# A change to a kernel

A Trainium2 kernel in raw Bass. Each change is traced through the code before it is run; then its result is given, and at the end why.

## The inputs

From the reference program:

~~~python
D_MODEL = 1024
BATCH = 1
SEQ = 512
DEPTH = 2
MEM_LEN = 256
BRANCH_WIDTH = D_MODEL // 2
N_BRANCH = 4
RWKV_HEAD_DIM = 64
RWKV_HEADS = BRANCH_WIDTH // RWKV_HEAD_DIM
RWKV_LORA = 64
RWKV_GN_EPS = 64e-5
MLA_NOPE = 64
MLA_ROPE = 32
MLA_V = 64
MLA_HEADS = BRANCH_WIDTH // MLA_V
MLA_Q_LORA = 3 * D_MODEL // 8
MLA_KV_LORA = D_MODEL // 4
ROPE_THETA = 10000.0
Q_BLOCK = 128
CONV_KERNEL = 31
XATTN_HEADS = 4
XATTN_HEAD_DIM = BRANCH_WIDTH // XATTN_HEADS
DEEPNORM_ALPHA = (2.0 * DEPTH) ** 0.25
DEEPNORM_BETA = (8.0 * DEPTH) ** -0.25
LN_EPS = 1e-5
RMS_EPS = 1e-6
MASK_VALUE = -1e30
RWKV_SHIFT_COLS = 3 * BRANCH_WIDTH + 2 * RWKV_LORA
SPLIT_SIZES = (
    RWKV_SHIFT_COLS, BRANCH_WIDTH,
    MLA_Q_LORA, MLA_KV_LORA, MLA_ROPE, BRANCH_WIDTH,
    2 * BRANCH_WIDTH, BRANCH_WIDTH,
    BRANCH_WIDTH, BRANCH_WIDTH,
    N_BRANCH * D_MODEL,
)
SPLIT_POINTS = tuple(int(s) for s in np.cumsum(SPLIT_SIZES)[:-1])
IN_COLS = int(sum(SPLIT_SIZES))
GRID_W = 64
def setup_inputs(seed=0):
    out = dict(first_inputs(seed))
    for name, value in second_inputs(seed + 1).items():
        if name != "x":
            out[name + "_2"] = value
    return out
def setup_inputs(seed=0):
    import zlib
    import numpy as np
    out = dict(_drawn_inputs(seed))
    spreads = {}
    factors = {'mem': 6.332,
     'b_gate': 8.0,
     'rwkv_w2': 8.0,
     'rwkv_a0': 8.0,
     'rwkv_a2': 2.762,
     'rwkv_k_k': 8.0,
     'rwkv_k_a': 8.0,
     'rwkv_lnx_g': 8.0,
     'rwkv_lnx_b': 8.0,
     'mla_q_norm': 8.0,
     'mla_w_uq': 5.014,
     'mla_kv_norm': 8.0,
     'mla_w_ukv': 3.745,
     'conv_b': 8.0,
     'conv_ln_g': 8.0,
     'conv_ln_b': 8.0,
     'xattn_w_mem_kv': 6.093,
     'ctx_2': 2.781,
     'b_ada_2': 2.886,
     'g_mix_2': 5.601,
     'g_ffn_2': 3.141,
     'q_gain_2': 8.0,
     'k_gain_2': 8.0,
     'pool_scale_2': 6.845}
    for name, (base, spread) in spreads.items():
        noise = np.random.default_rng([zlib.crc32(name.encode()), seed]).standard_normal(out[name].shape)
        drawn = base * np.exp(spread * noise) if base else spread * noise
        out[name] = __import__('jax').numpy.asarray(drawn.astype(out[name].dtype))
    for name, factor in factors.items():
        out[name] = (out[name] * factor).astype(out[name].dtype)
    return out
~~~

## The kernel

This version passes the check below. Parts that the changes do not touch are left out, as marked.

~~~python
from contextlib import ExitStack
import numpy as np
import concourse.bass as bass
from concourse import mybir
from concourse.alu_op_type import AluOpType as ALU
F32 = mybir.dt.float32
I32 = mybir.dt.int32
F32R = mybir.dt.float32r
ACT = mybir.ActivationFunctionType
AX_X = mybir.AxisListType.X
P = 128
T = 512
D = 1024
DK = D // P
# ... lines 15 to 17 left out
LAYERS = 2
MEM = 256
CTX = 256
HD = 64
# ... lines 22 to 111 left out
def build(nc, A):
    with ExitStack() as ctx:
        def sb(name, shape, dt=F32):
            return ctx.enter_context(nc.sbuf_tensor(name, shape, dt))
# ... lines 116 to 121 left out
        constants = nc.alloc_semaphore("second_constants")
        PS = ctx.enter_context(nc.psum_tensor("ps", [P, 8, 512], F32))
        turn = [0]
        def stage():
            turn[0] += 1
            return Names(pools[turn[0] % 2]), pools[(turn[0] + 1) % 2]
# ... lines 128 to 135 left out
def clear(sp, sems):
    for s in sems:
        sp.sem_clear(s)
def attention(nc, stage, PS, ident, causal, heads, dv, rows, blocks, query, key, value, nkeys, scale, out,
              probs, probsT, small, part):
    S, other = stage()
# ... lines 142 to 144 left out
    def turns(q):
        return (nkeys[q] + 511) // 512
    before = [0]
# ... lines 148 to 157 left out
    with nc.Block() as block:
        @block.sync
        def _(sp):
            clear(sp, other)
        @block.tensor
        def _(pe):
# ... lines 164 to 172 left out
            def turn(i):
# ... lines 174 to 203 left out
        def _(act):
            for i, (h, q) in enumerate(units):
                act.wait_ge(S("negmax"), i + 1)
                if i >= nbuf:
                    act.wait_ge(S("turned"), before[i - nbuf + 1])
                nc.scalar.activation(probs[i % nbuf][:, 0:nkeys[q]], scores(i, q), ACT.Exp, scale=scale, bias=stats[:, 1, i:i + 1],
                                     accum_out=stats[:, 2, i:i + 1]).then_inc(S("probs"), 1)
                if i >= 2 and (i - 2) % blocks == blocks - 1:
                    finish(act, (i - 2) // blocks)
            finish(act, heads - 1)
# ... lines 214 to 266 left out
def first(nc, ctx, A, PS, XH, XL, WR, mods, stage, loaded):
    def sb(name, shape, dt=F32):
        return ctx.enter_context(nc.sbuf_tensor(name, shape, dt))
# ... lines 270 to 276 left out
    BR = sb("BR", [P, NB * WT, T])
    X = sb("X", [P, 48 * T])
    def C(name, n=1, k=0):
        a = CCOL[name] + k
        return cst[:, a:a + n]
    def par_col(name, k=0):
        a = PCOL[name] + k
        return par[:, a:a + 1]
    def XT(i, n=1, w=T):
        return X[:, i * T:(i + n) * T] if n == 1 else X[:, i * T:i * T + n * w].rearrange("p (n t) -> p n t", n=n)
    ident = C("ident", P)
    S, other = stage()
    with nc.Block() as block:
        @block.sync
        def _(sp):
            for k in range(0, DK, 2):
                sp.dma_start(X[:, (4 + k) * T:(6 + k) * T], A["xT"][:, k * T:(k + 2) * T]).then_inc(S(f"x_in{k}"), 16)
                if k == 0:
                    sp.dma_start(cst[:, :], A["cst1"]).then_inc(loaded, 16)
                    sp.dma_start(X[64:96, 0:T].bitcast(I32), A["pos"].partition_broadcast(32)).then_inc(loaded, 16)
            sp.wait_ge(loaded, 32)
        @block.vector
        def _(dve):
# ... lines 300 to 309 left out
            pos, ang, turns, cosr = (X[64:96, i * T:(i + 1) * T] for i in range(4))
# ... lines 311 to 332 left out
        def _(act):
            for k in range(DK):
                act.wait_ge(S(f"x_in{k // 2 * 2}"), 16)
                nc.scalar.activation(XH[:, k, :], XT(4 + k), ACT.Copy).then_inc(S("x_hi"), 1)
            act.wait_ge(S("angles"), 1)
            nc.scalar.activation(rope[64:96, 0, :], X[64:96, 3 * T:4 * T], ACT.Sin).then_inc(S("sines"), 1)
            nc.scalar.activation(rope[64:96, 1, :], X[64:96, T:2 * T], ACT.Sin).then_inc(S("sines"), 1)
        @block.gpsimd
        def _(pool):
            for k in range(DK):
                pool.wait_ge(S("x_hi"), k + 1)
                nc.gpsimd.tensor_tensor(XL[:, k, :], XT(4 + k), xh[:, k, :], ALU.subtract).then_inc(S("x_lo"), 1)
    with nc.Fori(0, LAYERS) as layer:
        stream = Stream(WR, lambda n: A["w1"][bass.ds(layer, 1), n, :, :].rearrange("l p c -> p (l c)"), SPLIT1)
        def gemm(pe, bank, n, rhs, done, m=P, base=0, wait_bank=None):
# ... lines 348 to 364 left out
        S, other = stage()
        with nc.Block() as block:
            @block.sync
            def _(sp):
                clear(sp, other)
                sp.dma_start(par[:, :], A["par1"][bass.ds(layer, 1), :, :].rearrange("l p c -> p (l c)")).then_inc(S("par"), 16)
                stream.send(sp, n0 + RW_TILES + RING - 1)
                sp.wait_ge(S("par"), 16)
            @block.tensor
            def _(pe):
                for t in range(RW_TILES):
                    if t >= 4:
                        pe.wait_ge(S("evicted"), t - 3)
                    gemm3(pe, t % 4, n0 + t, XH, XL, S("product"))
            @block.scalar
            def _(act):
                stream.hi(nc, act, n0 + PARTS)
                for t in range(RW_TILES):
                    act.wait_ge(S("product"), t + 1)
                    nc.scalar.activation(praw[:, t, 1:T + 1], PS[:, t % 4, :], ACT.Copy).then_inc(S("evicted"), 1)
                    stream.hi(nc, act, n0 + min(t + 3, RW_TILES + 1))
            @block.gpsimd
            def _(pool):
                stream.lo(nc, pool, n0 + RW_TILES + 1)
# ... lines 389 to 407 left out
        BT, KT = BR[:, 8:12, :], BR[:, 12:16, :]
        S, other = stage()
        with nc.Block() as block:
            @block.sync
            def _(sp):
                clear(sp, other)
# ... lines 414 to 424 left out
                    nc.tensor.matmul(PS[:, c, :], C("head_ones", P), TMP[:, c, :], start=True, stop=True).then_inc(S("knorm2"), 1)
# ... lines 426 to 428 left out
                    nc.tensor.matmul(PS[:, 4 + c, :], C("head_ones", P), TMP[:, c, :], start=True, stop=True).then_inc(S("bonus_sum"), 1)
# ... lines 430 to 504 left out
        VF = M[:, 8:12, :]
        TB, TK, TV = XT(12, 4), XT(16, 4), XT(4, 4)
# ... lines 507 to 513 left out
        S, other = stage()
        with nc.Block() as block:
            @block.sync
            def _(sp):
                clear(sp, other)
            @block.tensor
            def _(pe):
                for i in range(12):
                    src = (BT, KT, VF)[i // 4]
                    if i >= 4:
                        pe.wait_ge(S("tok"), i - 3)
                    for c in range(4):
                        mm = nc.tensor.transpose(PS[:, i % 4, c * P:(c + 1) * P], src[:, c, (i % 4) * P:(i % 4 + 1) * P], ident)
                    mm.then_inc(S("turned"), 1)
            @block.scalar
            def _(act):
                for i in range(12):
                    act.wait_ge(S("turned"), i + 1)
                    dst = (TB, TK, TV)[i // 4]
                    nc.scalar.activation(dst[:, i % 4, :], PS[:, i % 4, :], ACT.Copy).then_inc(S("tok"), 1)
            @block.vector
            def _(dve):
                nc.vector.tensor_copy(PC, PP[:, :, :, 64]).then_inc(S("pc"), 1)
                nc.vector.memset(XT(24), 0.0).then_inc(S("pc"), 1)
                nc.vector.memset(ZS, 0.0).then_inc(S("pc"), 1)
                dve.wait_ge(S("turned"), 12)
                nc.vector.memset(US, 0.0).then_inc(S("pc"), 1)
# ... lines 541 to 562 left out
        S, other = stage()
        with nc.Block() as block:
            @block.sync
            def _(sp):
                clear(sp, other)
# ... lines 568 to 745 left out
        QL, QN = XT(4, 5), XT(9, 5)
        SQ, KP, RST = XT(14, 5), XT(19), XT(20, 2)
        KPR, ROT = XT(22), XT(23, 2)
        QH, KH, VV = XT(30, 8), XT(38, 8), XT(26, 4)
        pe_rows = slice(64, 96)
        S, other = stage()
        with nc.Block() as block:
            @block.sync
            def _(sp):
                clear(sp, other)
                stream.send(sp, n0 + 11 + RING - 1)
            @block.tensor
            def _(pe):
                for c in range(4):
                    nc.tensor.matmul(PS[:, 4 + c, :], C("head_ones", P), YY[:, c, :], start=True, stop=True).then_inc(S("rwkv_sum"), 1)
# ... lines 761 to 764 left out
                            nc.tensor.matmul(PS[:, 4 + c, :], C("head_ones", P), YSQ[:, c, :], start=True, stop=True).then_inc(S("rwkv_sumsq"), 1)
# ... lines 766 to 770 left out
                nc.tensor.matmul(PS[64:96, 6, :], cst[64:96, CCOL["swap"]:CCOL["swap"] + 32], KP[pe_rows, :], start=True, stop=True).then_inc(S("swapped"), 1)
                for t in range(5):
                    pe.wait_ge(S("sq"), t + 1)
                    pe.wait_ge(S("evicted"), t + 1)
                    bank = 0 if t < 3 else 1
# ... lines 776 to 795 left out
                    nc.tensor.matmul(PS[pe_rows, 6 + h % 2, :], cst[64:96, CCOL["swap"]:CCOL["swap"] + 32], QH[pe_rows, h, :],
                                     start=True, stop=True).then_inc(S("q_swapped"), 1)
# ... lines 798 to 861 left out
            def _(dve):
# ... lines 863 to 872 left out
                cos, sin = rope[pe_rows, 0, :], rope[pe_rows, 1, :]
# ... lines 874 to 895 left out
            def _(pool):
                stream.lo(nc, pool, n0 + 6)
                pool.wait_ge(S("kp_rot"), 1)
                pool.wait_ge(S("rwkv_branch"), 4)
                for h in range(8):
                    nc.gpsimd.tensor_copy(KH[pe_rows, h, :], KPR[pe_rows, :]).then_inc(S("kp_copied"), 1)
                pool.wait_ge(S("kp_copied"), 8)
                stream.lo(nc, pool, n0 + 11 + 1)
        attention(nc, stage, PS, ident, C("causal", P), heads=8, dv=64, rows=96, blocks=4,
                  query=lambda h: QH[0:96, h, :], key=lambda h: KH[0:96, h, :],
                  value=lambda h, kb: VV[:, kb, h * 64:(h + 1) * 64], nkeys=[128, 256, 384, 512],
                  scale=96.0 ** -0.5, out=lambda h: BR[64 * (h % 2):64 * (h % 2) + 64, 4 + h // 2, :],
# ... lines 908 to 911 left out
        QX, KX, VX = XT(22, 4), X[:, 26 * T:28 * T].rearrange("p (h t) -> p h t", h=4), XT(28, 2)
        memT = XT(44, 8, MEM)
        GNOW, GLATER = XT(30, 4), XT(34, 8)
        S, other = stage()
        with nc.Block() as block:
            @block.sync
            def _(sp):
                clear(sp, other)
                sp.dma_start(X[:, 44 * T:48 * T], A["memT"]).then_inc(S("mem"), 16)
                stream.send(sp, ng + 16 + RING - 1)
                sp.wait_ge(S("mem"), 16)
            @block.tensor
            def _(pe):
# ... lines 925 to 958 left out
                for c in range(4):
                    pe.wait_ge(S("sq"), c + 1)
                    mm = nc.tensor.matmul(PS[:, 1, :], C("ones", P), SQ[:, c, :], start=(c == 0), stop=(c == 3))
                mm.then_inc(S("sumsq"), 1)
            @block.scalar
            def _(act):
# ... lines 965 to 970 left out
                for t in range(10):
# ... lines 972 to 976 left out
                    dst, src = ((QX[:, t, :], PS[:, 4 + t % 4, :]) if t < 4 else (KX[:, t - 4, :], PS[:, 4 + t % 4, 0:MEM]) if t < 8
                                else (VX[:, t - 8, :], PS[:, 2 + t - 8, :]))
                    a.activation(dst, src, ACT.Copy).then_inc(S("evicted"), 1)
# ... lines 980 to 986 left out
                for c in range(4):
                    act.wait_ge(S("centred"), c + 1)
                    a.activation(SQ[:, c, :], Y0[:, c, :], ACT.Square).then_inc(S("sq"), 1)
                act.wait_ge(S("sumsq"), 1)
                a.activation(RST, PS[:, 1, :], ACT.Ln, scale=1.0 / W, bias=C("eps", 1, 2)).then_inc(S("log"), 1)
                act.wait_ge(S("log"), 1)
                a.activation(RST, RST, ACT.Exp, scale=-0.5).then_inc(S("rstd"), 1)
                for c in range(4):
                    act.wait_ge(S("normed"), c + 1)
                    a.activation(BR[:, 8 + c, :], Y0[:, c, :], ACT.Silu, scale=par_col("cln_g", c), bias=par_col("cln_b", c)).then_inc(S("branch"), 1)
            @block.vector
            def _(dve):
# ... lines 999 to 1017 left out
                for c in range(4):
                    v.scalar_tensor_tensor(out=Y0[:, c, :], in0=PS[:, 0, :], scalar=-1.0 / W, in1=ACC[:, c, :], op0=ALU.mult, op1=ALU.add).then_inc(S("centred"), 1)
                dve.wait_ge(S("rstd"), 1)
                dve.wait_ge(S("centred"), 4)
                for c in range(4):
                    dve.wait_ge(S("sq"), c + 1)
                    v.tensor_tensor(Y0[:, c, :], Y0[:, c, :], RST, ALU.mult).then_inc(S("normed"), 1)
            @block.gpsimd
            def _(pool):
                stream.lo(nc, pool, ng + 2)
                for t in range(16):
                    if t < 8:
                        pool.wait_ge(S("silu"), t + 1)
                        nc.gpsimd.tensor_tensor(BR[:, t, :], BR[:, t, :], GNOW[:, t % 4, :], ALU.mult).then_inc(S("gated"), 1)
                    stream.lo(nc, pool, ng + min(t + 3, 16 + 1))
        attention(nc, stage, PS, ident, None, heads=4, dv=128, rows=128, blocks=4,
                  query=lambda h: QX[:, h, :], key=lambda h: KX[:, h, :],
                  value=lambda h, kb: VX[:, kb, h * P:(h + 1) * P], nkeys=[256] * 4,
                  scale=128.0 ** -0.5, out=lambda h: BR[:, 12 + h, :],
                  probs=[XT(0), XT(1), XT(2)], probsT=[XT(4, 4), XT(8, 4)], small=XT(14), part=lambda h: 0)
        n0 = FIRST["merge"]
        MG = XT(12, 8)
# ... lines 1040 to 1046 left out
        S, other = stage()
        with nc.Block() as block:
            @block.sync
            def _(sp):
                clear(sp, other)
                for c in range(2):
                    sp.dma_start(CB[:, c, :], A["cond"][c].partition_broadcast(P)).then_inc(S("cond"), 16)
                for t in range(48):
                    stream.send(sp, n0 + t + RING)
                    if t >= 4:
                        sp.wait_ge(S("ada"), 2 * (t - 3))
                    sp.dma_start(rows_of(t), A["ada"][bass.ds(layer, 1), t, :, :].rearrange("l p c -> p (l c)")).then_inc(S(f"rows{t % 4}"), 16)
            @block.tensor
            def _(pe):
                for m in range(8):
                    for n in range(4):
# ... lines 1063 to 1068 left out
                        bank = 4 + i % 4
# ... lines 1070 to 1085 left out
            def _(act):
                stream.hi(nc, act, gate_chunk(1) + 1)
                act.wait_ge(S("cond"), 32)
                nc.scalar.activation(CB, CB, ACT.Silu).then_inc(S("silu_c"), 1)
                for i in range(32):
                    act.wait_ge(S("gate_product"), i + 1)
                    if i >= 4:
                        act.wait_ge(S("weighted"), i - 3)
                    nc.scalar.activation(XT(i % 4), PS[:, i % 4, :], ACT.Sigmoid, bias=par_col("b_gate", 8 * (i % 4) + i // 4)).then_inc(S("gate"), 1)
                    stream.hi(nc, act, min(gate_chunk(i + 2) + 1, n0 + 48))
            @block.vector
            def _(dve):
                v = nc.vector
                for i in range(32):
# ... lines 1100 to 1102 left out
                    dst = MG[:, m, :] if n == 0 else XT(8 + i % 4)
                    if i >= 4 and n:
                        dve.wait_ge(S("merged"), 3 * m - 3 + n)
                    v.tensor_tensor(dst, PS[:, 4 + i % 4, :], XT(i % 4), ALU.mult).then_inc(S("weighted"), 1)
                    if n:
# ... lines 1108 to 1110 left out
                        v.tensor_tensor(MG[:, m, :], MG[:, m, :], XT(8 + i % 4), ALU.add).then_inc(S("merged"), 1)
                    if i == 0:
                        dve.wait_ge(S("silu_c"), 1)
                    for t in range(48 * i // 32, 48 * (i + 1) // 32):
                        dve.wait_ge(S(f"rows{t % 4}"), 16 * (t // 4 + 1))
                        for c in range(2):
                            if 2 * t + c:
                                dve.wait_ge(S("ada"), 2 * t + c)
                            v.tensor_tensor_reduce(PROD, rows_of(t), CB[:, c, :], 1.0, 0.0, ALU.mult, ALU.add, AD[:, t, c:c + 1]).then_inc(S("ada"), 1)
                dve.wait_ge(S("ada"), 96)
                v.tensor_copy(mods[:, bass.ds(layer, 1), :].rearrange("p l m -> p (l m)"), X[:, 4 * T:4 * T + 96]).then_inc(S("mods"), 1)
            @block.gpsimd
            def _(pool):
                stream.lo(nc, pool, gate_chunk(1) + 1)
                for t in range(8):
                    nc.gpsimd.tensor_tensor(BR[:, 8 + t, :], BR[:, 8 + t, :], GLATER[:, t, :], ALU.mult).then_inc(S("gated"), 1)
                    if t == 3:
                        stream.lo(nc, pool, gate_chunk(2) + 1)
                stream.lo(nc, pool, n0 + 48)
        n0 = FIRST["out"]
        RR, SQ, RST = XT(0, 8), XT(8, 8), XT(16)
        S, other = stage()
        with nc.Block() as block:
            @block.sync
            def _(sp):
                clear(sp, other)
                stream.send(sp, n0 + 8)
            @block.tensor
            def _(pe):
# ... lines 1140 to 1147 left out
                for t in range(8):
                    pe.wait_ge(S("sq"), t + 1)
                    mm = nc.tensor.matmul(PS[:, 5, :], C("ones", P), SQ[:, t, :], start=(t == 0), stop=(t == 7))
                mm.then_inc(S("sumsq"), 1)
            @block.scalar
            def _(act):
                a = nc.scalar
                for t in range(8):
                    act.wait_ge(S("centred"), t + 1)
                    a.activation(SQ[:, t, :], RR[:, t, :], ACT.Square).then_inc(S("sq"), 1)
                act.wait_ge(S("sumsq"), 1)
                a.activation(RST, PS[:, 5, :], ACT.Ln, scale=1.0 / D, bias=C("eps", 1, 2)).then_inc(S("log"), 1)
                act.wait_ge(S("log"), 1)
                a.activation(RST, RST, ACT.Exp, scale=-0.5).then_inc(S("rstd"), 1)
                for t in range(8):
                    act.wait_ge(S("normed"), t + 1)
                    a.activation(SQ[:, t, :], RR[:, t, :], ACT.Identity, scale=par_col("ln_g", t), bias=par_col("ln_b", t)).then_inc(S("x_new"), 1)
            @block.gpsimd
            def _(pool):
                for t in range(0, 6, 2):
                    pool.wait_ge(S("x_high"), t + 1)
                    nc.gpsimd.tensor_tensor(XL[:, t, :], SQ[:, t, :], xh[:, t, :], ALU.subtract).then_inc(S("x_low_pool"), 1)
            @block.vector
            def _(dve):
                v = nc.vector
                for t in range(8):
                    dve.wait_ge(S("product"), t + 1)
                    v.scalar_tensor_tensor(out=RR[:, t, :], in0=xh[:, t, :], scalar=DEEP_ALPHA, in1=PS[:, t % 4, :], op0=ALU.mult, op1=ALU.add).then_inc(S("residual_high"), 1)
                    dve.wait_ge(S("residual_high"), t + 1)
                    v.scalar_tensor_tensor(out=RR[:, t, :], in0=XL[:, t, :].bitcast(F32), scalar=DEEP_ALPHA, in1=RR[:, t, :], op0=ALU.mult, op1=ALU.add).then_inc(S("residual"), 1)
                dve.wait_ge(S("sum"), 1)
                for t in range(8):
                    v.scalar_tensor_tensor(out=RR[:, t, :], in0=PS[:, 4, :], scalar=-1.0 / D, in1=RR[:, t, :], op0=ALU.mult, op1=ALU.add).then_inc(S("centred"), 1)
                dve.wait_ge(S("rstd"), 1)
                for t in range(8):
                    dve.wait_ge(S("sq"), t + 1)
                    v.tensor_tensor(RR[:, t, :], RR[:, t, :], RST, ALU.mult).then_inc(S("normed"), 1)
# ... lines 1185 to 1194 left out
        S, other = stage()
        with nc.Block() as block:
            @block.sync
            def _(sp):
                clear(sp, other)
                clear(sp, WR[3])
                clear(sp, WR[4:])
CKV = CTX + T
# ... lines 1203 to 1207 left out
for _name, _n in (("g_mix", 8), ("g_ffn", 8), ("b_ada", 48), ("q_gain", 1), ("k_gain", 1), ("pool_scale", 2),
# ... lines 1209 to 1214 left out
for _name, _n in (("ident", 128), ("head_ones", 128), ("ones", 128), ("swap", 128), ("eps", 1), ("cos", T), ("sin", T), ("cs64", 256),
                  ("count_x", 2 * T), ("count_c", 2 * CTX)):
# ... lines 1217 to 1227 left out
def second(nc, ctx, A, PS, XH, XL, WR, mods, stage, constants, stored):
    def sb(name, shape, dt=F32):
        return ctx.enter_context(nc.sbuf_tensor(name, shape, dt))
    cst = sb("cst2", [P, NCST2])
    par = sb("par2", [P, NPAR2])
    cT = sb("cT", [P, DK, CTX])
    mod = sb("mod", [P, 48, 2])
    gain = sb("gain", [P, 2, 8, 2])
    xT = sb("xT", [P, DK, T])
    def C(name, n=1, k=0):
        a = CCOL2[name] + k
        return cst[:, a:a + n]
    def par_col(name, k=0, n=1):
        a = PCOL2[name] + k
        return par[:, a:a + n]
    def tiles_of(X, i, n=1, w=T):
        a = X[:, i * T:i * T + n * w]
        return a if n == 1 else a.rearrange("p (n t) -> p n t", n=n)
    ident = C("ident", P)
    eps = C("eps")
    early = CCOL2["cos"]
    SH1, SC1, GA1, SH2, SC2, GA2 = (8 * i for i in range(6))
    S, other = stage()
    with nc.Block() as block:
        @block.sync
# ... lines 1253 to 1260 stand in the diff
            for t in range(0, DK, 2):
                nc.vector.tensor_tensor(xT[:, t:t + 2, :], XH[:, t:t + 2, :].bitcast(F32), XL[:, t:t + 2, :].bitcast(F32), ALU.add).then_inc(S("x_whole"), 1)
    for layer in range(LAYERS):
        update = layer < LAYERS - 1
        stream = Stream(WR, lambda n: A["w2"][layer, n, :, :], list(range(NCHUNK2)))
        used = WR[4]
        room = ExitStack()
        mixed = room.enter_context(nc.sbuf_tensor(f"mixed{layer}", [P, 12 * T], F32))
        lower = ExitStack()
        Y = lower.enter_context(nc.sbuf_tensor(f"tiles{layer}", [P, 32 * T], F32))
        above = ExitStack()
        HC, HCL = (above.enter_context(nc.sbuf_tensor(f"context_{part}{layer}", [P, DK, CTX], F32R))[:, :, :] for part in ("high", "low"))
        def XT(i, n=1, w=T):
            return tiles_of(Y, i, n, w)
        streams = [dict(name="x", n=T, src=xT, h=XH, l=XL, k=0, bank=0), dict(name="c", n=CTX, src=cT, h=HC, l=HCL, k=1, bank=4)]
        def mark(n, first):
            return used if n and first else None
        def gemm(pe, n, outs, ready=None):
            stream.wait_split(pe, n)
            for i, (ps, high, low, done) in enumerate(outs):
                for k in range(DK):
                    if ready is not None:
# ... lines 1283 to 1286 left out
        S, other = stage()
        with nc.Block() as block:
            @block.sync
            def _(sp):
                clear(sp, other)
                sp.dma_start(par[:, :], A["par2"][layer]).then_inc(S("par"), 16)
                stream.send(sp, RING)
                sp.wait_ge(S("par"), 16)
            @block.scalar
            def _(act):
                stream.hi(nc, act, PARTS)
            @block.gpsimd
            def _(pool):
                stream.lo(nc, pool, PARTS)
            @block.vector
            def _(dve):
                v = nc.vector
                dve.wait_ge(S("par"), 16)
                v.tensor_tensor(mod[:, :, :], mods[:, layer, :].rearrange("p (m c) -> p m c", m=48),
                                par_col("b_ada", 0, 48)[:, :, None].to_broadcast([P, 48, 2]), ALU.add).then_inc(S("mod"), 1)
                dve.wait_ge(S("mod"), 1)
                for i, (sc, g) in enumerate(((SC1, "g_mix"), (SC2, "g_ffn"))):
                    v.tensor_scalar(gain[:, i, :, :], mod[:, sc:sc + 8, :], 1.0, None, ALU.add).then_inc(S("one_plus"), 1)
                dve.wait_ge(S("one_plus"), 2)
                for i, (sc, g) in enumerate(((SC1, "g_mix"), (SC2, "g_ffn"))):
                    v.tensor_tensor(gain[:, i, :, :], gain[:, i, :, :], par_col(g, 0, 8)[:, :, None].to_broadcast([P, 8, 2]), ALU.mult).then_inc(S("gain"), 1)
        class Norm:
            def __init__(self, S, which, shift, sts, scratch):
                self.S, self.which, self.shift, self.sts = S, which, shift, sts
                self.slots = {"x": tiles_of(scratch, 0, 4), "c": tiles_of(scratch, 4, 4, CTX)}
                self.inverse = {"x": tiles_of(scratch, 6), "c": tiles_of(scratch, 7)[:, 0:CTX]}
            def tensor(self, pe):
                for s in self.sts:
                    nm, n = s["name"], s["n"]
                    for t in range(DK):
                        pe.wait_ge(self.S("sq" + nm), t + 1)
                        nc.tensor.matmul(PS[:, s["bank"], 0:n], C("ones", P), self.slots[nm][:, t % 4, :], start=(t == 0), stop=(t == DK - 1)).then_inc(self.S("summed" + nm), 1)
            def scalar(self, act):
                a, S = nc.scalar, self.S
                for s in self.sts:
                    nm = s["name"]
                    for t in range(DK):
                        if t >= 4:
                            act.wait_ge(S("summed" + nm), t - 3)
                        a.activation(self.slots[nm][:, t % 4, :], s["src"][:, t, :], ACT.Square).then_inc(S("sq" + nm), 1)
                for s in self.sts:
                    nm, n = s["name"], s["n"]
                    act.wait_ge(S("summed" + nm), DK)
                    a.activation(self.inverse[nm], PS[:, s["bank"], 0:n], ACT.Ln, scale=1.0 / D, bias=eps).then_inc(S("log" + nm), 1)
                    act.wait_ge(S("log" + nm), 1)
                    a.activation(self.inverse[nm], self.inverse[nm], ACT.Exp, scale=-0.5).then_inc(S("rstd" + nm), 1)
                for s in self.sts:
                    nm = s["name"]
                    for t in range(DK):
                        act.wait_ge(S("normed" + nm), t + 1)
                        a.activation(s["h"][:, t, :], self.slots[nm][:, t % 4, :], ACT.Identity, bias=mod[:, self.shift + t, s["k"]:s["k"] + 1]).then_inc(S("h" + nm), 1)
            def vector(self, dve):
                S = self.S
                for s in self.sts:
                    nm = s["name"]
                    def normed(t):
                        if t >= 4:
                            dve.wait_ge(S("l" + nm), t - 3)
                        nc.vector.scalar_tensor_tensor(out=self.slots[nm][:, t % 4, :], in0=s["src"][:, t, :], scalar=gain[:, self.which, t, s["k"]:s["k"] + 1],
                                                       in1=self.inverse[nm], op0=ALU.mult, op1=ALU.mult).then_inc(S("normed" + nm), 1)
                    dve.wait_ge(S("rstd" + nm), 1)
                    for t in range(4):
                        normed(t)
                    for t in range(DK):
                        dve.wait_ge(S("h" + nm), t + 1)
                        nc.vector.scalar_tensor_tensor(out=s["l"][:, t, :], in0=self.slots[nm][:, t % 4, :], scalar=mod[:, self.shift + t, s["k"]:s["k"] + 1],
                                                       in1=s["h"][:, t, :].bitcast(F32), op0=ALU.add, op1=ALU.subtract).then_inc(S("l" + nm), 1)
                        if t + 4 < DK:
                            normed(t + 4)
            def ready(self, pe, s, k):
                pe.wait_ge(self.S("l" + s["name"]), k + 1)
        n0 = FIRST2["in"]
        def padded(at, n):
            return Y[:, at:at + 2 * (n + 16)].rearrange("p (c t) -> p c t", c=2)
        QR, KR, FO, VV = XT(0, 4), XT(4, 2), XT(13, 2), XT(16, 6, P)
        QRc, KRc, FOc = XT(6, 4, CTX), XT(8, 2, CTX), XT(15, 2, CTX)
        PL, PLc = padded(9 * T, T), padded(9 * T + 2 * XB, CTX)
        tiles = [("q", i) for i in range(4)] + [("k", i) for i in range(2)] + [("v", 0)] + [("p", i) for i in range(2)] + [("f", i) for i in range(2)]
# ... lines 1370 to 1375 stand in the diff
            @block.sync
            def _(sp):
                clear(sp, other)
                stream.send(sp, n0 + 11 + RING - 1)
                if layer == 0:
# ... lines 1381 to 1388 stand in the diff
                    for s in streams:
# ... lines 1390 to 1398 stand in the diff
                                    norm.ready(pe, s, k)
                                mm = three(nc, PS[:, bank, 0:s["n"]], tile_of(stream.high(n), k), tile_of(stream.low(n), k),
                                           s["h"][:, k, :], s["l"][:, k, :], k == 0, k == DK - 1, mark(n, first))
                                first = False
                        else:
                            for q in range(s["n"] // P):
                                for k in range(DK):
                                    mm = three(nc, PS[:, bank, q * P:(q + 1) * P], s["h"][:, k, q * P:(q + 1) * P], s["l"][:, k, q * P:(q + 1) * P],
                                               tile_of(stream.high(n), k), tile_of(stream.low(n), k), k == 0, k == DK - 1, mark(n, first))
                                    first = False
# ... lines 1409 to 1417 stand in the diff
                        if t not in plan[s["name"]]:
                            continue
# ... lines 1420 to 1497 stand in the diff
             "c": dict(p=PLc, f=FOc, mx=MXc, dft=DFT[:, :, :, 0:T:2], norm=float(np.sqrt(2.0)), g=Y[:, 5 * T:7 * T], f2=XT(31, 2, CTX), cnt=C("count_c", 2 * CTX).rearrange("p (c t) -> p c t", c=2))}
        S, other = stage()
        with nc.Block() as block:
            @block.sync
            def _(sp):
                clear(sp, other)
                sp.dma_start(Z[:, 0:8 * T], A["dft"]).then_inc(S("dft"), 16)
                sp.wait_ge(S("dft"), 16)
            @block.gpsimd
            def _(pool):
                g = nc.gpsimd
                done = [0]
                def link(ins):
                    done[0] += 1
                    ins.then_inc(S("pool_step"), 1)
                    pool.wait_ge(S("pool_step"), done[0])
                for s in full:
                    u, n = U[s["name"]], s["n"]
                    w = n + 16
                    s2, s4, s8, mean = (Y[:, i * XB:i * XB + w] for i in range(4))
                    link(g.memset(u["p"][:, :, 0:8], 0.0))
                    link(g.memset(u["p"][:, :, 8 + n:16 + n], 0.0))
                    for c in range(2):
                        src = u["p"][:, c, :]
                        rows = slice(0, P)
                        link(g.tensor_tensor(s2[:, 1:w], src[:, 0:w - 1], src[:, 1:w], ALU.add))
                        link(g.tensor_tensor(s4[:, 2:w - 2], s2[:, 1:w - 3], s2[:, 3:w - 1], ALU.add))
                        lo, hi = s2[0:64, 8:8 + n], s4[64:128, 8:8 + n]
                        if c:
                            link(g.tensor_tensor(s8[:, 4:w - 4], s4[:, 2:w - 6], s4[:, 6:w - 2], ALU.add))
                            link(g.tensor_tensor(s2[64:128, 8:8 + n], s8[64:128, 4:4 + n], s8[64:128, 12:12 + n], ALU.add))
# ... lines 1529 to 1531 left out
                        link(g.tensor_tensor(src[:, 8:8 + n], mean[:, 0:n], src[:, 8:8 + n], ALU.subtract))
                    g.memset(mean[:, 0:1], 0.0).then_inc(S("d" + s["name"]), 1)
            @block.tensor
            def _(pe):
                for s in full:
                    nm, n, b = s["name"], s["n"], s["bank"]
                    u, nq = U[nm], s["n"] // P
                    for q in range(nq):
                        if q >= 2:
                            pe.wait_ge(S("g" + nm), q - 1)
                        for c in range(2):
                            mm = nc.tensor.matmul(PS[:, b + q % 2, c * 256:(c + 1) * 256], u["f"][:, c, q * P:(q + 1) * P], C("cs64", 256), start=True, stop=True)
# ... lines 1544 to 1552 left out
                    for c in range(2):
                        pe.wait_ge(S("f_out" + nm), c + 1)
                        nc.tensor.matmul(PS[:, b + 2 + c, 0:n], par_col("w_four", c * P, P), u["f2"][:, c, :], start=True, stop=True).then_inc(S("y" + nm), 1)
                for s in full:
                    nm, n, b = s["name"], s["n"], s["bank"]
                    for c in range(2):
                        pe.wait_ge(S("d" + nm), 1)
                        pe.wait_ge(S("y_out" + nm), c + 1)
                        nc.tensor.matmul(PS[:, b + 2 + c, 0:n], par_col("w_pool", c * P, P), U[nm]["p"][:, c, 8:8 + n], start=True, stop=True).then_inc(S("pooled" + nm), 1)
            @block.scalar
            def _(act):
                a = nc.scalar
                for s in full:
                    nm, n, b = s["name"], s["n"], s["bank"]
# ... lines 1567 to 1570 left out
                    for c in range(2):
                        act.wait_ge(S("f" + nm), c + 1)
                        a.activation(u["f2"][:, c, :], PS[:, b + c, 0:n], ACT.Copy, scale=u["norm"]).then_inc(S("f_out" + nm), 1)
# ... lines 1574 to 1576 left out
                for s in full:
                    nm, n, b = s["name"], s["n"], s["bank"]
                    for c in range(2):
                        act.wait_ge(S("pooled" + nm), c + 1)
                        a.activation(U[nm]["mx"][:, 4 + c, :], PS[:, b + 2 + c, 0:n], ACT.Copy, scale=par_col("pool_scale", c)).then_inc(S("pool_out"), 1)
        def half(h):
            return slice(64 * (h % 2), 64 * (h % 2) + 64)
        attention(nc, stage, PS, ident, None, heads=8, dv=64, rows=64, blocks=T // P,
                  query=lambda h: QN[half(h), h // 2, :], key=lambda h: KA[half(h), h // 4, :],
                  value=lambda h, kb: VV[:, kb, (h // 4) * 64:(h // 4) * 64 + 64], nkeys=[CKV] * (T // P),
                  scale=HD ** -0.5, out=lambda h: MX[half(h), h // 2, :],
                  probs=[Y[:, a:a + CKV] for a in (12 * T, 12 * T + CKV, 27 * T)], probsT=[XT(0, 6), XT(6, 6)], small=XT(29), part=lambda h: 64 * (h % 2))
        if update:
            attention(nc, stage, PS, ident, None, heads=8, dv=64, rows=64, blocks=CTX // P,
                      query=lambda h: QNc[half(h), h // 2, :], key=lambda h: KA[half(h), h // 4, 0:CTX],
                      value=lambda h, kb: VV[:, kb, (h // 4) * 64:(h // 4) * 64 + 64], nkeys=[CTX] * (CTX // P),
                      scale=HD ** -0.5, out=lambda h: MXc[half(h), h // 2, :],
                      probs=[XT(a)[:, 0:CTX] for a in (12, 13, 14)], probsT=[XT(0, 2), XT(6, 2)], small=XT(29), part=lambda h: 64 * (h % 2))
        def project(first, kt, rhs, gate, split=()):
            S, other = stage()
            chunks = kt
            with nc.Block() as block:
                @block.sync
                def _(sp):
                    clear(sp, other)
                    stream.send(sp, min(first + chunks + RING - 1, NCHUNK2))
# ... lines 1603 to 1616 left out
                                mm = three(nc, PS[:, s["bank"] + m % 4, 0:s["n"]], tile_of(stream.high(n), b), tile_of(stream.low(n), b),
                                           high[:, k, :], low[:, k, :], k == 0, k == kt - 1, mark(n, i == 0 and b == 0))
# ... lines 1619 to 1621 left out
                def _(act):
                    for x, high, low in split:
                        nc.scalar.activation(high, x, ACT.Copy).then_inc(S("high"), 1)
                    stream.hi(nc, act, min(first + chunks + 1, NCHUNK2))
                @block.gpsimd
                def _(pool):
                    stream.lo(nc, pool, min(first + chunks + 1, NCHUNK2))
                @block.vector
                def _(dve):
                    for i, (x, high, low) in enumerate(split):
                        dve.wait_ge(S("high"), i + 1)
                        nc.vector.tensor_tensor(low, x, high.bitcast(F32), ALU.subtract).then_inc(S("low"), 1)
                    for m in range(8):
                        for s in full:
                            dve.wait_ge(S("product" + s["name"]), m + 1)
                            nc.vector.scalar_tensor_tensor(out=s["src"][:, m, :], in0=PS[:, s["bank"] + m % 4, 0:s["n"]], scalar=mod[:, gate + m, s["k"]:s["k"] + 1],
                                                           in1=s["src"][:, m, :], op0=ALU.mult, op1=ALU.add).then_inc(S("added" + s["name"]), 1)
        above.close()
        lower.close()
        with nc.sbuf_tensor(f"mixed_parts{layer}", [P, 24 * T], F32R) as parts:
# ... lines 1642 to 1650 left out
        scratch = room.enter_context(nc.sbuf_tensor(f"hidden_scratch{layer}", [P, 8 * T], F32))
# ... lines 1652 to 1655 left out
        for part in range(2):
            n0 = FIRST2[f"up{part}"]
            S, other = stage()
            norm = None if part else Norm(S, 1, SH2, full, scratch)
            with nc.Block() as block:
                @block.sync
                def _(sp):
                    clear(sp, other)
                    stream.send(sp, n0 + 2 * FH + RING - 1)
                @block.tensor
                def _(pe):
                    if norm is not None:
                        norm.tensor(pe)
                    for t in range(FH):
                        if t >= 2:
                            for s in full:
                                pe.wait_ge(S("act" + s["name"]), t - 1)
                        for j in range(2):
                            gemm(pe, n0 + 2 * t + j, [(PS[:, s["bank"] + 2 * (t % 2) + j, 0:s["n"]], s["h"], s["l"], S(("gate", "up")[j] + s["name"])) for s in full],
                                 norm.ready if norm is not None and t == j == 0 else None)
                @block.scalar
                def _(act):
# ... lines 1678 to 1684 left out
                    for t in range(FH):
                        for s in full:
# ... lines 1687 to 1689 left out
                            nc.scalar.activation(SG[s["name"]][:, t % 2, :], PS[:, s["bank"] + 2 * (t % 2), 0:s["n"]], ACT.Silu).then_inc(S("silu" + s["name"]), 1)
# ... lines 1691 to 1708 left out
                def _(dve):
                    if norm is not None:
                        norm.vector(dve)
                    for t in range(FH):
                        for s in full:
# ... lines 1714 to 1717 left out
                            nc.vector.tensor_tensor(PR[s["name"]][:, t % 2, :], PS[:, s["bank"] + 2 * (t % 2) + 1, 0:s["n"]], SG[s["name"]][:, t % 2, :], ALU.mult).then_inc(S("act" + s["name"]), 1)
            project(FIRST2[f"down{part}"], FH, FFN, GA2)
        room.close()
        S, other = stage()
        with nc.Block() as block:
            @block.sync
            def _(sp):
                clear(sp, other)
                clear(sp, WR[3])
                clear(sp, WR[4:])
    S, other = stage()
    with nc.Block() as block:
        @block.sync
        def _(sp):
            sp.dma_start(A["out"], xT[:, :, :].rearrange("p k t -> p (k t)")).then_inc(stored, 16)
            sp.wait_ge(stored, 16)
# ... lines 1734 to 1920 left out
def kernel(**inputs):
# ... lines 1922 to 1925 left out
    arrays, A = {}, {}
    for name, a in {**layouts(I), **layouts2(I)}.items():
        a = np.ascontiguousarray(a)
        arrays[f"in_{name}"] = a
        A[name] = nc.dram_tensor(f"in_{name}", a.shape, mybir.dt.from_np(a.dtype), kind="ExternalInput").ap()
    A["out"] = nc.dram_tensor("out_0", (P, DK * T), F32, kind="ExternalOutput").ap()
# ... lines 1932 to 1935 left out
~~~

## The check

Each version is built for the chip and then run in the instruction-level simulator with its race detector on. The run must end, and the outputs must be finite and agree with the reference within bounds. A version can fail by a data race, a semaphore race, a deadlock, NaN or inf, wrong values, a read of memory that it has not written, or a refusal by the build. The simulator fills memory that was never written with NaN and refuses most reads of bytes that still belong to an earlier tile. The race detector takes semaphore waits and drains, with what follows from them, as order. Queue order serves between TensorE's matmuls and transposes, except in the row-tile case below; on another engine it does not order a compute instruction's write after an earlier compute instruction's read, whatever the distance. It also counts as data races, when nothing orders them, two engines on one PSUM bank and 32-partition quadrant, reads included; two matmuls from different row tiles of one tiling mode into one bank and quadrant; and two Pool instructions in which different Q7 cores both read or both write the same 16 partitions, the cores being counted from each operand's start partition. A wait on an engine's compute instruction covers its earlier compute instructions. Most reads of SBUF or PSUM bytes last written under another tensor's name are refused, padding included.

## Change 1, to the kernel above

~~~diff
--- before.py
+++ after.py
@@ -1253,8 +1253,8 @@
         def _(sp):
             clear(sp, other)
             sp.dma_start(cst[:, 0:early], A["cst2"][:, 0:early]).then_inc(S("in"), 16)
+            sp.dma_start(cT[:, :, :].rearrange("p k t -> p (k t)"), A["ctxT"]).then_inc(S("in"), 16)
             sp.dma_start(cst[:, early:NCST2], A["cst2"][:, early:NCST2]).then_inc(constants, 16)
-            sp.dma_start(cT[:, :, :].rearrange("p k t -> p (k t)"), A["ctxT"]).then_inc(S("in"), 16)
             sp.wait_ge(S("in"), 32)
         @block.vector
         def _(dve):
@@ -1370,6 +1370,17 @@
         plan = {"x": tiles, "c": tiles if update else [t for t in tiles if t[0] in "kv"]}
         where = {"x": {"q": QR, "k": KR, "f": FO, "p": PL[:, :, 8:8 + T], "v": VV[:, 2:6, :]},
                  "c": {"q": QRc, "k": KRc, "f": FOc, "p": PLc[:, :, 8:8 + CTX], "v": VV[:, 0:2, :]}}
+        KA = XT(18, 2, CKV)
+        QN, QNc = XT(21, 4), XT(25, 4, CTX)
+        MX, MXc = tiles_of(mixed, 0, 8), tiles_of(mixed, 8, 8, CTX)
+        items = [(QR[:, i, :], T, "q_gain", QN[:, i, :], True) for i in range(4)]
+        items += [(KR[:, i, :], T, "k_gain", KA[:, i, CTX:CKV], True) for i in range(2)]
+        items += [(KRc[:, i, :], CTX, "k_gain", KA[:, i, 0:CTX], False) for i in range(2)]
+        if update:
+            items += [(QRc[:, i, :], CTX, "q_gain", QNc[:, i, :], False) for i in range(4)]
+        def scratch(i):
+            n = items[i][1]
+            return mixed[:, i * T:(i + 1) * T] if i < 6 else mixed[:, 6 * T + (i - 6) * CTX:6 * T + (i - 6) * CTX + n]
         S, other = stage()
         norm = Norm(S, 0, SH1, streams, Y[:, 18 * T:26 * T])
         with nc.Block() as block:
@@ -1381,8 +1392,24 @@
                     sp.wait_ge(constants, 16)
             @block.tensor
             def _(pe):
+                def head_sums():
+                    for i, (raw, n, g, dst, turn) in enumerate(items):
+                        pe.wait_ge(S("sq"), i + 1)
+                        if i >= 2:
+                            pe.wait_ge(S("log"), i - 1)
+                        nc.tensor.matmul(PS[:, 2 + i % 2, 0:n], C("head_ones", P), scratch(i), start=True, stop=True).then_inc(S("sumsq"), 1)
+                def turns():
+                    for i in range(6):
+                        pe.wait_ge(S("normed"), i + 1)
+                        if i >= 2:
+                            pe.wait_ge(S("sin"), i - 1)
+                        nc.tensor.matmul(PS[:, 6 + i % 2, :], C("swap", P), items[i][0], start=True, stop=True).then_inc(S("swapped"), 1)
                 norm.tensor(pe)
                 for j, t in enumerate(tiles):
+                    if j == 7:
+                        head_sums()
+                    if j == 9:
+                        turns()
                     n = n0 + j
                     stream.wait_split(pe, n)
                     first = True
@@ -1390,9 +1417,9 @@
                         if t not in plan[s["name"]]:
                             continue
                         i = plan[s["name"]].index(t)
-                        if i >= 4:
-                            pe.wait_ge(S("evicted" + s["name"]), i - 3)
-                        bank = s["bank"] + i % 4
+                        if i >= 2:
+                            pe.wait_ge(S("evicted" + s["name"]), i - 1)
+                        bank = s["bank"] + i % 2
                         if t[0] != "v":
                             for k in range(DK):
                                 if i == 0:
@@ -1409,9 +1436,41 @@
                         mm.then_inc(S("product" + s["name"]), 1)
             @block.vector
             def _(dve):
+                v = nc.vector
+                def rotate(i):
+                    dst = items[i][3]
+                    dve.wait_ge(S("normed"), i + 1)
+                    if i >= 2:
+                        dve.wait_ge(S("rotated"), i - 1)
+                    v.tensor_tensor(XT(27 + i % 2), items[i][0], C("cos", T), ALU.mult).then_inc(S("cos"), 1)
+                    dve.wait_ge(S("swapped"), i + 1)
+                    v.tensor_tensor(XT(29 + i % 2), PS[:, 6 + i % 2, :], C("sin", T), ALU.mult).then_inc(S("sin"), 1)
+                    dve.wait_ge(S("cos"), i + 1)
+                    dve.wait_ge(S("sin"), i + 1)
+                    v.tensor_tensor(dst, XT(27 + i % 2), XT(29 + i % 2), ALU.add).then_inc(S("rotated"), 1)
                 norm.vector(dve)
+                if layer == 0:
+                    dve.wait_ge(constants, 16)
+                for i, (raw, n, g, dst, turn) in enumerate(items):
+                    dve.wait_ge(S("rstd"), i + 1)
+                    v.scalar_tensor_tensor(out=raw if turn else dst, in0=raw, scalar=par_col(g), in1=scratch(i),
+                                           op0=ALU.mult, op1=ALU.mult).then_inc(S("normed"), 1)
+                for i in range(6):
+                    rotate(i)
             @block.scalar
             def _(act):
+                def head_squares():
+                    act.wait_ge(S("evictedx"), 6)
+                    act.wait_ge(S("evictedc"), 6 if update else 2)
+                    for i, (raw, n, g, dst, turn) in enumerate(items):
+                        nc.scalar.activation(scratch(i), raw, ACT.Square).then_inc(S("sq"), 1)
+                def head_deviations():
+                    for i, (raw, n, g, dst, turn) in enumerate(items):
+                        act.wait_ge(S("sumsq"), i + 1)
+                        nc.scalar.activation(scratch(i), PS[:, 2 + i % 2, 0:n], ACT.Ln, scale=1.0 / HD, bias=eps).then_inc(S("log"), 1)
+                    for i in range(len(items)):
+                        act.wait_ge(S("log"), i + 1)
+                        nc.scalar.activation(scratch(i), scratch(i), ACT.Exp, scale=-0.5).then_inc(S("rstd"), 1)
                 norm.scalar(act)
                 for j, t in enumerate(tiles):
                     for s in streams:
@@ -1420,78 +1479,23 @@
                         i = plan[s["name"]].index(t)
                         act.wait_ge(S("product" + s["name"]), i + 1)
                         dst = where[s["name"]][t[0]]
-                        src = PS[:, s["bank"] + i % 4, 0:s["n"]]
+                        src = PS[:, s["bank"] + i % 2, 0:s["n"]]
                         if t[0] == "v":
                             src = src.rearrange("p (q c) -> p q c", c=P)
                         else:
                             dst = dst[:, t[1], :]
                         nc.scalar.activation(dst, src, ACT.Copy).then_inc(S("evicted" + s["name"]), 1)
                     stream.hi(nc, act, n0 + min(j + 3, 11 + 1))
+                    if j == 5:
+                        head_squares()
+                    if j == 6:
+                        head_deviations()
             @block.gpsimd
             def _(pool):
                 stream.lo(nc, pool, n0 + 11 + 1)
         above.close()
         above = ExitStack()
         Z = above.enter_context(nc.sbuf_tensor(f"more_tiles{layer}", [P, 9 * T], F32))
-        KA = XT(18, 2, CKV)
-        QN, QNc = XT(21, 4), XT(25, 4, CTX)
-        MX, MXc = tiles_of(mixed, 0, 8), tiles_of(mixed, 8, 8, CTX)
-        items = [(QR[:, i, :], T, "q_gain", QN[:, i, :], True) for i in range(4)]
-        items += [(KR[:, i, :], T, "k_gain", KA[:, i, CTX:CKV], True) for i in range(2)]
-        items += [(KRc[:, i, :], CTX, "k_gain", KA[:, i, 0:CTX], False) for i in range(2)]
-        if update:
-            items += [(QRc[:, i, :], CTX, "q_gain", QNc[:, i, :], False) for i in range(4)]
-        S, other = stage()
-        with nc.Block() as block:
-            @block.sync
-            def _(sp):
-                clear(sp, other)
-            def scratch(i):
-                n = items[i][1]
-                return mixed[:, i * T:(i + 1) * T] if i < 6 else mixed[:, 6 * T + (i - 6) * CTX:6 * T + (i - 6) * CTX + n]
-            @block.tensor
-            def _(pe):
-                for i, (raw, n, g, dst, turn) in enumerate(items):
-                    pe.wait_ge(S("sq"), i + 1)
-                    if i >= 4:
-                        pe.wait_ge(S("log"), i - 3)
-                    nc.tensor.matmul(PS[:, i % 4, 0:n], C("head_ones", P), scratch(i), start=True, stop=True).then_inc(S("sumsq"), 1)
-                for i in range(6):
-                    pe.wait_ge(S("normed"), i + 1)
-                    if i >= 4:
-                        pe.wait_ge(S("sin"), i - 3)
-                    nc.tensor.matmul(PS[:, 4 + i % 4, :], C("swap", P), items[i][0], start=True, stop=True).then_inc(S("swapped"), 1)
-            @block.scalar
-            def _(act):
-                a = nc.scalar
-                for i, (raw, n, g, dst, turn) in enumerate(items):
-                    a.activation(scratch(i), raw, ACT.Square).then_inc(S("sq"), 1)
-                for i, (raw, n, g, dst, turn) in enumerate(items):
-                    act.wait_ge(S("sumsq"), i + 1)
-                    a.activation(scratch(i), PS[:, i % 4, 0:n], ACT.Ln, scale=1.0 / HD, bias=eps).then_inc(S("log"), 1)
-                for i in range(len(items)):
-                    act.wait_ge(S("log"), i + 1)
-                    a.activation(scratch(i), scratch(i), ACT.Exp, scale=-0.5).then_inc(S("rstd"), 1)
-            @block.vector
-            def _(dve):
-                v = nc.vector
-                def rotate(i):
-                    dst = items[i][3]
-                    dve.wait_ge(S("normed"), i + 1)
-                    if i >= 2:
-                        dve.wait_ge(S("rotated"), i - 1)
-                    v.tensor_tensor(XT(27 + i % 2), items[i][0], C("cos", T), ALU.mult).then_inc(S("cos"), 1)
-                    dve.wait_ge(S("swapped"), i + 1)
-                    v.tensor_tensor(XT(29 + i % 2), PS[:, 4 + i % 4, :], C("sin", T), ALU.mult).then_inc(S("sin"), 1)
-                    dve.wait_ge(S("cos"), i + 1)
-                    dve.wait_ge(S("sin"), i + 1)
-                    v.tensor_tensor(dst, XT(27 + i % 2), XT(29 + i % 2), ALU.add).then_inc(S("rotated"), 1)
-                for i, (raw, n, g, dst, turn) in enumerate(items):
-                    dve.wait_ge(S("rstd"), i + 1)
-                    v.scalar_tensor_tensor(out=raw if turn else dst, in0=raw, scalar=par_col(g), in1=scratch(i),
-                                           op0=ALU.mult, op1=ALU.mult).then_inc(S("normed"), 1)
-                    if 1 <= i <= 6:
-                        rotate(i - 1)
         full = streams if update else streams[:1]
         DFT = Z[:, 0:8 * T].rearrange("p (q c t) -> p q c t", q=4, c=2)
         U = {"x": dict(p=PL, f=FO, mx=MX, dft=DFT, norm=1.0, g=Y[:, 27 * T:31 * T], f2=XT(7, 2), cnt=C("count_x", 2 * T).rearrange("p (c t) -> p c t", c=2)),
~~~

### Trace

1. Hunks in order.
   - Start-up loads: the `cT` load moves ahead of the late-constants load; semaphores `in` and `constants`.
   - Definitions of `KA`, `QN`, `QNc`, `MX`, `MXc`, `items` and `scratch` move ahead of the in-projection block; tiles of `Y` and `mixed`.
   - Tensor: `head_sums` (banks 2, 3) runs before j=7 and `turns` (banks 6, 7) before j=9. Projection banks shrink to `s["bank"] + i % 2`, that is 0, 1 and 4, 5, with waits `i - 1`.
   - Vector: gains and rotations follow `norm.vector`, with a wait on `constants` in layer 0.
   - Scalar: `head_squares` after j=5 and `head_deviations` after j=6, each behind that trip's `stream.hi`.
   - The separate block, with its barrier, is removed.

2. Start-up. `in` still gets two increments of 16, and `sp.wait_ge(S("in"), 32)` needs both. `constants` has its own semaphore. `early` is the column of `cos`, so `ident`, `head_ones`, `ones`, `swap` and `eps` lie in the first load. The late `cos` and `sin` are read after `dve.wait_ge(constants, 16)`. This closes.

3. Projection banks. Tile i=2 waits for `evicted` >= 1, which is the eviction of tile 0 from the same bank. Tile 10 waits for 9, eviction 8. The norm sums sit in banks 0 and 4; tile 0 of each stream waits through `norm.ready` for its l's, which follow `rstd`, which follows the Ln that read the bank. Projections use 0, 1, 4, 5, head sums 2, 3, turns 6, 7, so the PSUM bank rule of the Trainium skill (two engines may not meet on one bank and quadrant) is met across the groups.

4. Head-sum banks. Matmul i=2 reuses bank 2 and waits for `log` >= 1, the Ln of item 0; i=11 waits for 10, the Ln of item 9. Turn i=2 waits for `sin` >= 1, and i=5 for 4. Both counts match the reuse distance of two.

5. Does KA or QN overwrite live norm scratch? The norm holds tiles 18 to 25 of `Y`: x slots 18-21, c slots 22-23, inverses 24 and 25. `KA` covers 18-20, `QN` 21-24, `QNc` 25-26. Vector's first writes there follow `dve.wait_ge(S("rstd"), ...)`. That traces back through `log`, `sumsq`, `sq`, then `act.wait_ge(S("evictedx"), 6)` and the `evictedc` wait to projections that waited for all eight l's of each stream. With `update` false, context still has k0 and k1, so the count 2 is reached and its first tile has i=0. Scalar's reads of the slots precede the l's. All old reads are ordered.

6. Scratch and raw tiles. Scalar squares into `scratch(i)`, the tensor engine reads it, and Ln rewrites it after `sumsq` >= i+1. Exp waits for `log`, Vector for `rstd`. Vector's in-place write of `raw` follows the square by the same chain, and the turn matmul waits for `normed`. Temporaries are tiles 27-30, reused after `rotated` >= i-1. `QR` is 0-3, `KR` 4-5, `QRc` 6-7, `KRc` 8, `VV` ends at 17.5; no overlap. The names `sq`, `log`, `rstd` and `normed` differ from the norm's `sqx`, `logx` and so on.

7. Do the new points on the two queues wait on each other? Scalar after j=5 needs only evictions it has itself issued, then posts every `sq`. Scalar at j=6 evicts the v tiles, runs `stream.hi(nc, act, n0 + min(6 + 3, 12))`, and only then enters `head_deviations`. The tensor engine, after the j=6 products, enters `head_sums`: items 0 and 1 pass, and item 2 waits for `log` >= 1. That comes from `head_deviations`, so it lies behind the hi call.

8. What does that hi call need? The bound n0+9 means splitting chunks up to n0+8. Writing a split slot requires that its earlier chunk was consumed; the tensor side reports this by `mark(n, first)`, which returns `used` on the first matmul of chunk n. Thus `used` = n says chunk n-1 is finished. With `PARTS` slots, chunk n0+8 needs `used` >= n0+9-PARTS.

9. The value of `PARTS` and the body of `hi` are in left-out lines. The printed bounds speak about it. `stream.send` stops at n0+11+RING-1 and hi and lo at n0+11+1; a block of 11 chunks posts `used` only to n0+10, which allows splitting the count n0+11+PARTS-1. Equality with n0+12 gives PARTS=2. The start `n0 + PARTS` followed by t+3 after trip 0, and the parallel `ng + 2` followed by t+3, give the same steps 2, 3, 4. A value of 3 would make the trip-0 call empty and the ends one short, which is legal though less natural.

10. With two slots, chunk n0+8 takes the slot of n0+6, released by the first matmul of n0+7. That is the j=7 matmul, behind `head_sums` on the tensor queue. Scalar holds in hi for `used` >= n0+7; the tensor engine holds in item 2 of `head_sums` for `log` >= 1. Neither can advance. Vector waits for `rstd` and Pool's lo for scalar's hi, so nothing else breaks the ring. With three slots, `used` >= n0+6 is met by j=6 and the ring opens.

11. Does `turns` at j=9 form a similar ring? It needs `normed` and `sin` from Vector, which need `rstd` from scalar's j=6 work, finished before scalar's later hi calls. No ring there.

12. Weighing. Memory, banks and counts close; the riskiest reuse, `KA` and `QN` over the norm scratch, is closed by the `rstd` chain. What remains is the ring between the j=6 `stream.hi` and `head_sums`, certain on every schedule if two split slots exist, as the block-end bounds suggest. The forecast is a hang in layer 0, with a pass as the alternative if there are more slots.

Verdict before the run: it deadlocks (chance of passing: 40 in 100).

### Result

The version deadlocked.

~~~text
DeadlockException: Deadlock detected!
simulate(): machine quiescent with 37 timeline(s) still parked — deadlock:
  core 0 I-10115: parked on SemWait { wait: SyncWait { sync_type: semaphore, id: 162, ant_name: Some("stage1_12"), wait_mode: sem_ge_imm, wait_value: Some(1), wait_reg: None }, receive_overhead_ns: 29 }
  core 0 I-10425: parked on SemWait { wait: SyncWait { sync_type: semaphore, id: 172, ant_name: Some("stage1_22"), wait_mode: sem_ge_imm, wait_value: Some(1), wait_reg: None }, receive_overhead_ns: 7 }
[cut]
~~~

## Trying a fix

Step 10 found this ring. Counting names by first use, likely from zero, `stage1_12` is `log` (>= 1, `head_sums` item 2) and `stage1_22` is `rstd` (>= 1, Vector's gains); the other 35 entries are cut. A repair must post `log` before scalar's j=6 `stream.hi`.

~~~diff
--- before.py
+++ after.py
@@ -1486,9 +1486,9 @@
                             dst = dst[:, t[1], :]
                         nc.scalar.activation(dst, src, ACT.Copy).then_inc(S("evicted" + s["name"]), 1)
+                    if j == 6:
+                        head_deviations()
                     stream.hi(nc, act, n0 + min(j + 3, 11 + 1))
                     if j == 5:
                         head_squares()
-                    if j == 6:
-                        head_deviations()
             @block.gpsimd
             def _(pool):
~~~

`head_deviations` now needs only `sumsq`, and `head_sums` only `sq`, already posted, and `log`. Tensor then reaches j=7, whose chunk was split after j=5, and its first matmul releases scalar's `stream.hi`. The hi call after j=8 may wait for j=9 behind `turns`, but `turns` then needs Vector alone, which has every `rstd`. The main risk is a data race or semaphore race that the hang hid; the traced reuse chains of steps 5 and 6 hold, so a pass is likely. Chance of passing: 88 in 100.

The patched version passed the check.

The run confirms that the ring is gone and shows no second fault; the patched version was not run on a chip. The patch cures and adds no wait. It gives up the split of chunk n0+8 ahead of the deviations. "A repair must post `log`" is too strong: `head_sums()` before j=8 would let the first matmul of j=7 release the hi call. The name numbering was a guess at left-out lines, marked "likely".

## Why change 1 failed

The deciding rule comes from the code: each engine runs its waits in program order, so a wait must not precede the increment on which its own release depends. Before the change the head sums stood in a later block, so no `log` wait lay between projection chunks. A chip would hang too, as the Trainium skill lists an unsatisfiable set of semaphore waits as a cause of hangs (not run).

The trace in hindsight. Step 10 decided it, on the order found in step 7. Steps 8 to 10 rested on left-out lines: the body of `hi` and the value of `PARTS`. Moving one call ahead of `stream.hi` makes the patched version pass, which settles that this hi call holds ScalarE and tells against the three-slot reading. The passing run also supports the closures of steps 2 to 6 in the simulator.

To carry over. When a later block's work is merged into a streamed matmul loop, check that no prefetch call standing before a new increment waits for a matmul that is queued behind the wait on that increment.
